# A change to a kernel

A Trainium2 kernel in raw Bass. Each change is traced through the code before it is run; then its result is given, and at the end why.

## The inputs

From the reference program:

~~~python
D_MODEL = 1024
BATCH = 1
SEQ = 256
DEPTH = 2
BLOCK = 128
MLA_HEADS = 8
MLA_NOPE = 64
MLA_ROPE = 32
MLA_V = 64
MLA_Q_RANK = 256
MLA_KV_RANK = 128
ROPE_BASE = 10000.0
CONV_CH = 256
CONV_GROUPS = 4
CONV_WIDTH = 31
SWA_HEADS = 4
SWA_KV_HEADS = 2
SWA_HEAD_DIM = 64
WINDOW = 128
MLA_OUT = MLA_HEADS * MLA_V
SWA_OUT = SWA_HEADS * SWA_HEAD_DIM
D_MIX = MLA_OUT + CONV_CH + SWA_OUT
IN_SPLITS = (MLA_Q_RANK, MLA_KV_RANK, MLA_ROPE, 2 * CONV_CH,
             SWA_HEADS * SWA_HEAD_DIM, SWA_KV_HEADS * SWA_HEAD_DIM, SWA_KV_HEADS * SWA_HEAD_DIM)
D_IN = 256 + 128 + 32 + 512 + 256 + 128 + 128
N_SUBKEYS = 128
N_EXPERTS = N_SUBKEYS * N_SUBKEYS
PEER_HEADS = 8
PEER_QDIM = 256
PEER_TOPK = 16
DN_ALPHA = (2 * DEPTH) ** 0.25
DN_BETA = (8 * DEPTH) ** -0.25
EPS = 1e-6
ADA_SCALE = 0.1
kernel_name = "hybrid_mla_conformer_swa_peer_deepnorm"
_drawn_inputs = setup_inputs
def setup_inputs(seed: int = 0) -> dict:
    key = jax.random.key(seed)
    ks = jax.random.split(key, 32)
    f32 = jnp.float32
    L, D = DEPTH, D_MODEL
    def nrm(k, shape, scale):
        return jax.random.normal(k, shape, f32) * scale
    def gain(k, shape):
        return 1.0 + 0.02 * jax.random.normal(k, shape, f32)
    return {
        "x": nrm(ks[0], (BATCH, SEQ, D), 1.0),
        "c": nrm(ks[1], (BATCH, D), 1.0),
        "w_ada": nrm(ks[2], (L, D, 6 * D), ADA_SCALE * D ** -0.5),
        "b_ada": nrm(ks[3], (L, 6 * D), 0.02),
        "w_in": nrm(ks[4], (L, D, D_IN), D ** -0.5),
        "g_q": gain(ks[5], (L, MLA_Q_RANK)),
        "w_uq": nrm(ks[6], (L, MLA_Q_RANK, MLA_HEADS * (MLA_NOPE + MLA_ROPE)), MLA_Q_RANK ** -0.5),
        "g_kv": gain(ks[7], (L, MLA_KV_RANK)),
        "w_ukv": nrm(ks[8], (L, MLA_KV_RANK, MLA_HEADS * (MLA_NOPE + MLA_V)), MLA_KV_RANK ** -0.5),
        "w_dw": nrm(ks[9], (L, CONV_WIDTH, CONV_CH), CONV_WIDTH ** -0.5),
        "b_dw": nrm(ks[10], (L, CONV_CH), 0.02),
        "g_conv": gain(ks[11], (L, CONV_CH)),
        "b_conv": nrm(ks[12], (L, CONV_CH), 0.02),
        "w_pw": nrm(ks[13], (L, CONV_CH, CONV_CH), CONV_CH ** -0.5),
        "b_pw": nrm(ks[14], (L, CONV_CH), 0.02),
        "sinks": nrm(ks[15], (L, SWA_HEADS), 1.0),
        "w_o": nrm(ks[16], (L, D_MIX, D), DN_BETA * D_MIX ** -0.5),
        "g_ln1": gain(ks[17], (L, D)),
        "b_ln1": nrm(ks[18], (L, D), 0.02),
        "w_pq": nrm(ks[19], (L, D, PEER_HEADS * PEER_QDIM), D ** -0.5),
        "sub_keys": nrm(ks[20], (L, PEER_HEADS, 2, N_SUBKEYS, PEER_QDIM // 2), (PEER_QDIM // 2) ** -0.5),
        "u_tab": nrm(ks[21], (L, N_EXPERTS, D), D ** -0.5),
        "v_tab": nrm(ks[22], (L, N_EXPERTS, D), DN_BETA),
        "g_ln2": gain(ks[23], (L, D)),
        "b_ln2": nrm(ks[24], (L, D), 0.02),
    }
def setup_inputs(seed=0):
    import zlib
    import numpy as np
    out = dict(_drawn_inputs(seed))
    spreads = {}
    factors = {'g_q': 4.278, 'g_kv': 3.329, 'g_conv': 2.699, 'b_conv': 3.123, 'sinks': 5.752}
    for name, (base, spread) in spreads.items():
        noise = np.random.default_rng([zlib.crc32(name.encode()), seed]).standard_normal(out[name].shape)
        drawn = base * np.exp(spread * noise) if base else spread * noise
        out[name] = __import__('jax').numpy.asarray(drawn.astype(out[name].dtype))
    for name, factor in factors.items():
        out[name] = (out[name] * factor).astype(out[name].dtype)
    return out
~~~

## The kernel

This version passes the check below. Parts that the changes do not touch are left out, as marked.

~~~python
import concourse.bass as bass
from concourse import mybir
from concourse.alu_op_type import AluOpType as ALU
from contextlib import ExitStack
F32 = mybir.dt.float32
U32 = mybir.dt.uint32
ACT = mybir.ActivationFunctionType
AX = mybir.AxisListType
P = 128
LAYERS = 2
D = 1024
SEQ = 256
TB = SEQ // P
KC = D // P
Q_RANK, KV_RANK, ROPE, CONV, TAPS = 256, 128, 32, 256, 31
MH, NOPE, MV = 8, 64, 64
# ... lines 17 to 25 left out
PH, PK, TOPK, NSUB = 8, 128, 16, 128
# ... lines 27 to 36 left out
NCAND = sum(na * nb for _, na, nb in RECTS)
TOKS = P // TOPK
RUNS = P // TOKS
QUAD = 32
PER_QUAD = QUAD // TOKS
# ... lines 42 to 45 left out
C_SIN = C_COS + TB * ROPE // 2
C_IOTA = C_SIN + TB * ROPE // 2
C_ONES = C_IOTA + NCAND
C_LOW = C_ONES + P
C_HIGH = C_LOW + TOKS
C_COLUMN = C_HIGH + RUNS
C_PICKROW = C_COLUMN + PER_QUAD * QUAD
C_END = C_PICKROW + 1
Z_IDX, Z_COEF = 0, RUNS
# ... lines 55 to 61 stand in the diff
ADA_CHUNKS = 6 * D // ADA_N
# ... lines 63 to 68 stand in the diff
LAST_SLOT = TURNS * TOPK
def head_of(g):
    o = g % PH
    return o if g // PH % TB == 0 else PH - 1 - o
def wpq_loads():
    held, user, loads = {}, {}, []
    for g in range(TURNS):
        what = (g // (PH * TB), head_of(g))
        b = what[1] % 2
        if held.get(b) != what:
            loads.append((g, what[0], what[1], user.get(b)))
            held[b] = what
        user[b] = g
    return loads
def wpq_count(g):
    b = head_of(g) % 2
# ... lines 85 to 91 stand in the diff
BACK_X = {0: 118, 1: 82, 2: 82, 3: 82}
def gate_slot(m):
    return (m + 1) * PH * TOPK - (1 if m < BLOCKS - 1 else 20)
def bank_uses():
    uses = []
    def use(slot, *names):
        uses.extend((slot, name) for name in names)
    for l in range(LAYERS):
        for c in range(ADA_CHUNKS):
            use(ada_slot(l, c), ("ad", l, c))
            use(ada_slot(l, c) + 1.25, ("as", l, c))
    for m in range(BLOCKS):
        l, t = divmod(m, TB)
        b = BASE[m]
        for rel, names in ((5, "xa"), (6, "xb"), (8, "p0 p1 p2"), (24, "ra rb" if l else ""), (25, "sq sk"),
                           (27, "cn"), (28, "glu" if t else "glu wd"), (30, "q0 q1"), (31, "kv0 kv1"),
                           (36, "hq0 hq1"), (37, "hk0 hk1"), (39, "s0 s1 s2"), (41, "s3 s4 s5" if t else ""),
                           (46, "pt0 pt1 pt2"), (48, "pt3 pt4 pt5" if t else ""), (51, "o0 o1"),
                           (53, "ot0 ot1"), (56, "cr"), (58, "pw"), (59, "g0 g1"), (61, "w0 w1"), (79, "na nb"),
                           (SK_SLOT.get(m, 0), "" if t else "sk0 sk1 sk2 sk3"),
# ... lines 112 to 114 left out
    return [name for _, name in sorted(uses, key=lambda u: u[0])]
def in_slot_order(*jobs):
    ahead = [[next(job), n, job] for n, job in enumerate(jobs)]
    def upto(slot):
        while ahead:
            first = min(ahead, key=lambda a: (a[0], a[1]))
            if first[0] > slot:
                break
            try:
                first[0] = next(first[2])
            except StopIteration:
                ahead.remove(first)
    return upto
# ... lines 128 to 136 left out
def build(nc, x, c, w_ada, b_ada, w_in, g_q, w_uq, g_kv, w_ukv, w_dw, b_dw, g_conv, b_conv, w_pw,
          b_pw, sinks, w_o, g_ln1, b_ln1, w_pq, sub_keys, u_tab, v_tab, g_ln2, b_ln2, consts, out):
    ctx = ExitStack()
    with ctx:
        def sb(name, shape, dt=F32):
            return ctx.enter_context(nc.sbuf_tensor(name, shape, dt))
        cst = sb("cst", [P, C_END])
        ring = sb("ring", [P, UR + VR, D])
        xs = sb("xs", [P, TB, D])
        h = sb("h", [P, TB, D])
# ... lines 147 to 153 stand in the diff
        vrows = sb("vrows", [P, TB, MH, MV])
        vs = sb("vs", [P, TB, SKV * SD])
        ksT = sb("ksT", [P, SKV, SEQ])
        rows3 = sb("rows3", [P, AH * 2 * P])
        hc = sb("hc", [P, CC, PAD + P])
        rowbuf = sb("rowbuf", [P, ADA_N])
        cdiag = sb("cdiag", [P, DIAGS, P])
        modc = sb("modc", [P, LAYERS, COLS_B])
        colT = sb("colT", [P, LAYERS * (COLS_B + 4 * KC)])
        lift = sb("lift", [P, KC])
        ccol = sb("ccol", [P, KC])
        cpad = sb("cpad", [P, 2, P])
# ... lines 166 to 203 left out
        place = sb("place", [P, 2, RUNS, QUAD])
# ... lines 205 to 215 left out
        column_mask = cst[:, C_COLUMN:C_COLUMN + PER_QUAD * QUAD].rearrange("p (s m) -> p s m", s=PER_QUAD)
        def view(t, lo, *shape):
            n = 1
            for d in shape:
                n *= d
            ap = t[:, lo:lo + n]
            if len(shape) == 2:
                return ap.rearrange("p (a b) -> p a b", a=shape[0])
            if len(shape) == 3:
                return ap.rearrange("p (a b c) -> p a b c", a=shape[0], b=shape[1])
            return ap
        def rows(ap, parts, shape):
            return ap[0:parts].rearrange("p (a b) -> p a b", a=shape)
        def over(ap, n):
# ... lines 230 to 236 stand in the diff
        wukv = view(small, 1536, MH * (NOPE + MV))
        wpw = view(small, 2560, CC, CONV)
        raw_b, raw_ln = skT[0:LAYERS * COLS_B, 0, :], skT[0:4 * LAYERS * KC, 1, :]
        pT = view(win, 0, AH, 2, P)
        qrows = view(win, 3072, MH, QK)
        krows = view(win, 3840, MH, QK)
        qTh = view(win, 4608, MH, P)
        qsT = view(win, 5632, SH, P)
        cqT = view(win, 6144, 2, P)
        ckvT = view(win, 6400, P)
        crow = view(win, 6528, CONV)
        hnT = view(win, 6784, CC, P)
        sk_raw = view(win, 0, 2 * PH, PK)
        last_rows = view(win, 0, 2, D)
        S = view(rows3, 0, AH, 2 * P)
        proj = view(rows3, 0, O_VS)
        mixjunk = view(rows3, 1536, 512)
        rT = view(rows3, 2048, KC, P)
# ... lines 255 to 264 stand in the diff
        use_of = {name: u for u, name in enumerate(order)}
        def mcol(l, part, k):
            return modc[:, l, part * KC + k:part * KC + k + 1]
        def ln_cols(which, l):
            lo = LAYERS * COLS_B + (which * LAYERS + l) * KC
            return colT[:, lo:lo + KC]
        def ln_col(which, l, k):
            return ln_cols(which, l)[:, k:k + 1]
        def run_of(k):
            return PER_QUAD * (k % (P // QUAD)) + k // (P // QUAD)
        def conv_step(j):
            return j // CC, j % CC
        XN_ORDER = [(1, 0), (1, 1), (2, 0), (1, 2), (2, 1), (1, 3), (2, 2), (2, 3)]
# ... lines 278 to 284 stand in the diff
        u_used gelu_out coef_ready coef_turned place_ready v_used y_made y_out out_ready out_stored""".split()
        s = {n: ctx.enter_context(nc.semaphore(n)) for n in names}
        u_in = [ctx.enter_context(nc.semaphore(f"u_in{i}")) for i in range(UR)]
        v_in = [ctx.enter_context(nc.semaphore(f"v_in{i}")) for i in range(VR)]
        def full(eng, name):
            eng.wait_ge(s["bank_full"], use_of[name] + 1)
            return SHARED[use_of[name] % 3]
        def out_of(name):
            return s[f"bank_out{use_of[name] % 3}"]
        def taken(eng, name):
            eng.wait_ge(out_of(name), use_of[name] // 3 + 1)
        block = ctx.enter_context(nc.Block())
        u_flat = u_tab.rearrange("l e d -> (l e) d")
        v_flat = v_tab.rearrange("l e d -> (l e) d")
# ... lines 299 to 315 stand in the diff
                sp.dma_start(wukv, w_ukv[l]).then_inc(got, 16)
                sp.dma_start(wpw, w_pw[l].rearrange("(k p) n -> p k n", p=P)).then_inc(got, 16)
                sp.dma_start(wdraw[0:1, :], b_dw[l:l + 1, :]).then_inc(got, 16)
                sp.dma_start(wdraw[1:1 + TAPS, :], w_dw[l]).then_inc(got, 16)
                sp.dma_start(cols[:, 0:2], g_q[l].rearrange("(k p) -> p k", p=P), allow_slow_non_contiguous=True).then_inc(got, 16)
                sp.dma_start(cols[:, 2:3], g_kv[l].rearrange("(k p) -> p k", p=P), allow_slow_non_contiguous=True).then_inc(got, 16)
                for j, w in enumerate((g_conv, b_conv, b_pw)):
                    sp.dma_start(cols[:, 3 + 2 * j:5 + 2 * j], w[l].rearrange("(k p) -> p k", p=P),
                                 allow_slow_non_contiguous=True).then_inc(got, 16)
                sp.dma_start(sinkb[:, :], sinks[l:l + 1, :].to_broadcast([P, SH])).then_inc(got, 16)
            def startup():
                yield BASE[0]
                sp.dma_start(cst[:, :], consts).then_inc(s["consts_in"], 16)
                sp.dma_start(ccol[:, :], c.rearrange("b (k p) -> p (b k)", p=P), allow_slow_non_contiguous=True).then_inc(s["c_in"], 16)
                ada_load(0, 0)
                sp.dma_start(raw_b, b_ada.rearrange("l (j p) -> (l j) p", p=P)).then_inc(s["rows_in"], 16)
                for j, w in enumerate((g_ln1, b_ln1, g_ln2, b_ln2)):
# ... lines 333 to 361 stand in the diff
                for k in range(WIN_SLOTS):
                    win_load(m, k)
                for k in range(WIN_SLOTS, KC):
                    yield BASE[m] + 9 + 2 * (k - WIN_SLOTS)
                    sp.wait_ge(s["win_used"], 3 * m + k - WIN_SLOTS + 1)
                    win_load(m, k)
            def second_layer():
# ... lines 369 to 387 stand in the diff
                    sp.dma_start(last_rows[:, j, :], w[1:2, :].to_broadcast([P, D])).then_inc(s["ln_in"], 16)
            def query_weights():
                for g, l, hd, last in wpq_loads():
                    if last is not None:
                        yield TOPK * (last - 3) + 13
                        sp.wait_ge(s["q_made"], last + 1)
                        wpq_load(l, hd)
            def stores():
                for t in range(TB):
# ... lines 397 to 405 stand in the diff
        def _(pool):
            def gather_u(g, k):
                n = g * TOPK + k
                if k == 0:
                    pool.wait_ge(s["idx_ready"], g + 1)
                if n >= UR:
                    pool.wait_ge(s["u_used"], n - UR + 1)
# ... lines 413 to 416 left out
            def gather_v(g, k):
# ... lines 418 to 420 left out
                if n >= VR:
                    pool.wait_ge(s["v_used"], n - VR + 1)
                nc.gpsimd.indirect_dma_start(
                    out=ring[:, UR + n % VR, :], out_offset=None, in_=v_flat,
                    in_offset=bass.IndirectOffsetOnAxis(ap=vidx[:, g % 2, run_of(k):run_of(k) + 1], axis=0)
                ).then_inc(v_in[n % VR], 16)
            full(pool, ("ad", 0, ADA_CHUNKS - 1))
# ... lines 428 to 434 left out
        def _(act):
# ... lines 436 to 438 left out
            def normalise(to, src, st):
# ... lines 440 to 443 left out
                return f(to, src, ACT.Identity, scale=st[:, 2:3], bias=st[:, 3:4])
            def modulation(l):
                for k in range(ADA_CHUNKS):
                    yield ada_slot(l, k) + 0.75
                    if k:
                        full(act, ("as", l, k - 1))
                    bank = full(act, ("ad", l, k))
                    copy(rowbuf[:, :], bank[:, :]).then_inc(out_of(("ad", l, k)), 1)
            def second_norm(m, b):
                t = m % TB
                last = m == BLOCKS - 1
                if not last:
# ... lines 456 to 458 left out
                    copy(h[:, t, 512:D], Y[1][:, :]).then_inc(s["y_out"], 1)
# ... lines 460 to 466 left out
            def mixing(m, b):
                l, t = divmod(m, TB)
                cut = slice(t * P, (t + 1) * P)
                for half, name in enumerate(("xa", "xb")):
                    yield b + 6 + half
                    act.wait_ge(s["cols_ready"], 4 * l + 1)
                    bank = full(act, (name, m))
                    for k in range(4):
                        kk = 4 * half + k
                        e = f(hT[:, kk, cut], bank[:, k * P:(k + 1) * P], ACT.Identity,
                              scale=mcol(l, SC1, kk), bias=mcol(l, SH1, kk))
                    if l:
                        for k in range(4):
                            kk = 4 * half + k
                            e = f(rT[:, kk, :], bank[:, k * P:(k + 1) * P], ACT.Identity,
                                  scale=ln_col(G_LN2, l - 1, kk), bias=ln_col(B_LN2, l - 1, kk))
# ... lines 483 to 498 left out
                if l:
                    yield b + 24.5
                    for n, name in enumerate(("ra", "rb")):
# ... lines 502 to 507 left out
                for q, (lo, n) in enumerate(((O_CQ, Q_RANK), (O_CKV, KV_RANK))):
# ... lines 509 to 514 left out
                copy(ksT[0:SD, :, cut], rows(bank[:, 0:2 * P], SD, 2)).then_inc(out_of(("sk", m)), 1)
                yield b + 28
                act.wait_ge(s["small_in"], 16 * SMALL_LOADS * (l + 1))
# ... lines 518 to 531 left out
                taken(act, ("wd", TB * l))
# ... lines 533 to 555 left out
                def heads_out(what, to):
                    for n in range(2):
                        bank = full(act, (f"{what}{n}", m))
                        copy(to[0:QK, 4 * n:4 * n + 4, :], rows(bank, QK, 4)).then_inc(out_of((f"{what}{n}", m)), 1)
                for d in range(33, 52):
# ... lines 561 to 564 left out
                    if d == 38:
                        heads_out("hk", kTh[:, :, cut])
# ... lines 567 to 574 left out
                    if d == 47 or (d == 49 and t):
                        for n in range(3) if d == 47 else range(3, 6):
                            bank = full(act, (f"pt{n}", m))
                            if t:
                                to = pT[:, 2 * n:2 * n + 2, :, :].rearrange("p a b c -> p (a b c)")
                                e = copy(to, bank[:, :])
# ... lines 581 to 586 left out
                copy(hT[:, 0:4, cut], rows(bank, P, 4)).then_inc(out_of(("ot0", m)), 1)
                bank = full(act, ("ot1", m))
                copy(hT[:, 6:8, cut], rows(bank[:, 0:2 * P], P, 2)).then_inc(out_of(("ot1", m)), 1)
# ... lines 590 to 599 left out
                bank = full(act, ("pw", m))
                for n in range(CC):
                    e = f(hT[:, 4 + n, cut], bank[:, n * P:(n + 1) * P], ACT.Identity, bias=cols[:, 7 + n:8 + n])
                e.then_inc(out_of(("pw", m)), 1)
# ... lines 604 to 614 left out
                act.wait_ge(s["cols_ready"], 4 * l + 3)
                banks = [full(act, ("na", m)), full(act, ("nb", m))]
                for kk in range(KC):
                    e = f(hT[:, kk, cut], banks[kk // 4][:, kk % 4 * P:(kk % 4 + 1) * P], ACT.Identity,
                          scale=mcol(l, SC2, kk), bias=mcol(l, SH2, kk))
                e.then_inc(s["h2T_out"], 1)
                for kk in range(KC):
                    e = f(rT[:, kk, :], banks[kk // 4][:, kk % 4 * P:(kk % 4 + 1) * P], ACT.Identity,
                          scale=ln_col(G_LN1, l, kk), bias=ln_col(B_LN1, l, kk))
                    if kk % 4 == 3:
                        e.then_inc(out_of(("na" if kk < 4 else "nb", m)), 1)
# ... lines 626 to 629 left out
                for rel, pair, to in sorted(back, key=lambda e: e[0]):
                    yield b + rel
                    for n, name in enumerate(pair):
                        bank = full(act, (name, m))
                        copy(to[:, t, n * 512:(n + 1) * 512], bank[:, :]).then_inc(out_of((name, m)), 1)
# ... lines 635 to 658 left out
            f(ccol[:, :], ccol[:, :], ACT.Silu).then_inc(s["cs_ready"], 1)
# ... lines 660 to 663 left out
            upto = in_slot_order(modulation(0), mixing(0, BASE[0]), mixing(1, BASE[1]), modulation(1),
# ... lines 665 to 682 left out
        def _(dve):
            v = nc.vector
            chain = Chain(dve, s["dve_chain"])
            def statistics(src, n, st, at, done):
                parts = max(1, n // 512)
                for q in range(parts):
                    cut = slice(q * (n // parts), (q + 1) * (n // parts))
# ... lines 690 to 697 left out
            def modulation(l):
# ... lines 699 to 706 left out
                for k in range(ADA_CHUNKS):
# ... lines 708 to 722 left out
                    if k in (3, 5, 9, 11):
                        chain.sync()
                        dve.sem_inc(s["cols_ready"], 1)
            def second_norm(m, b):
# ... lines 727 to 733 left out
                else:
                    dve.wait_ge(s["y_made"], m + 1)
                    for n in range(2):
                        cut = slice(n * 512, (n + 1) * 512)
# ... lines 738 to 753 left out
            def mixing(m, b):
                l, t = divmod(m, TB)
                xt, ht = xs[:, t, :], h[:, t, :]
                half = ROPE // 2
# ... lines 758 to 775 left out
                sin = cst[:, C_SIN + t * half:C_SIN + (t + 1) * half]
                k1 = proj[:, O_KR:O_KR + half]
                k2 = proj[:, O_KR + half:O_KR + ROPE]
                for q, (a_, b_) in enumerate(((k1, cos), (k2, sin), (k1, sin), (k2, cos))):
                    chain(v.tensor_tensor(krot[:, q, :], a_, b_, ALU.mult))
                taken(dve, ("q1", m))
                q1 = qrows[:, :, NOPE:NOPE + half]
                q2 = qrows[:, :, NOPE + half:QK]
                tmp = [rows(mixjunk[:, q * MH * half:(q + 1) * MH * half], P, MH) for q in range(4)]
                for q, (a_, b_) in enumerate(((q1, cos), (q2, sin), (q1, sin), (q2, cos))):
# ... lines 786 to 792 left out
                chain(v.tensor_copy(krows[:, :, NOPE:NOPE + half], over(krot[:, 0, :], MH)))
                v.tensor_copy(krows[:, :, NOPE + half:QK], over(krot[:, 2, :], MH)).then_inc(s["rope_ready"], 1)
# ... lines 795 to 808 left out
                dve.wait_ge(s["small_in"], 16 * SMALL_LOADS * (l + 1))
# ... lines 810 to 827 left out
                bank = full(dve, ("o1", m))
                v.tensor_tensor(rows(ht[:, 512:768], P, SH), rows(bank[:, 0:256], P, SH), each(rinv[:, MH:AH], SD),
                                ALU.mult).then_inc(out_of(("o1", m)), 1)
# ... lines 831 to 840 left out
                for n in range(2):
                    cut = slice(n * 512, (n + 1) * 512)
                    bank = full(dve, (f"w{n}", m))
                    v.scalar_tensor_tensor(ht[:, cut], grow[:, cut], 1.0, bank[:, :], ALU.add, ALU.mult
                                           ).then_inc(out_of((f"w{n}", m)), 1)
                taken(dve, ("w0", m))
                taken(dve, ("w1", m))
# ... lines 848 to 850 left out
                statistics(xt, D, stat, 14, s["ln_stats"])
            def picks(g, part):
# ... lines 853 to 874 left out
                elif part == 3:
                    chain(v.tensor_scalar(topf[:, 0, :], topf[:, 0, :], float(NSUB), float(NEXP * (g // (PH * TB))),
# ... lines 877 to 889 left out
                elif part < 7:
                    lo = (part - 5) * (TOPK // 2)
                    cut = slice(lo, lo + TOPK // 2)
                    chain(v.tensor_tensor(eq, each(posf[:, cut], NCAND), over(iota_row, TOPK // 2), ALU.is_equal))
# ... lines 894 to 896 left out
                    chain(v.tensor_reduce(eidf[:, cut], eq, AX.X, ALU.add))
# ... lines 898 to 903 left out
            def pairs(to, of):
                lo = 0
                for a, na, nb in RECTS:
                    chain(v.tensor_tensor(rows(to[:, lo:lo + na * nb], P, na), each(of[:, 0, a:a + na], nb),
                                          over(of[:, 1, 0:nb], na), ALU.add))
                    lo += na * nb
            def product(g, k):
# ... lines 911 to 914 left out
                v.scalar_tensor_tensor(ring[:, n % UR, :], ring[:, n % UR, :], 1.0, h[:, g // PH % TB, :], ALU.mult,
# ... lines 916 to 932 left out
            def placements(g):
                dve.wait_ge(s["coef_turned"], g + 1)
                for q in range(P // QUAD):
                    lo = q * PER_QUAD
                    e = v.tensor_tensor(place[:, g % 2, lo:lo + PER_QUAD, :], column_mask,
                                        each(Z_BANK[:, Z_COEF + lo:Z_COEF + lo + PER_QUAD], QUAD), ALU.mult)
# ... lines 939 to 941 left out
            chain(v.memset(cpad[:, :, :], 0.0))
            chain.sync()
            for n in range(2):
                v.tensor_copy(cpad[:, n, 0:QUAD], ccol[:, n * (KC - 1):n * (KC - 1) + 1].to_broadcast([P, QUAD])
                              ).then_inc(s["cpad_ready"], 1)
            dve.wait_ge(s["cols_out"], 1)
            upto = in_slot_order(modulation(0), mixing(0, BASE[0]), mixing(1, BASE[1]), modulation(1),
                                 second_norm(0, BASE[2]), mixing(2, BASE[2]), second_norm(1, BASE[3]), mixing(3, BASE[3]),
                                 second_norm(2, (BLOCKS - 1) * P), second_norm(3, LAST_SLOT))
            for i in range(-2, TURNS):
                for k in range(TOPK):
# ... lines 953 to 958 left out
                    upto(i * TOPK + k)
# ... lines 960 to 963 left out
            upto(LAST_SLOT + P)
        @block.tensor
        def _(pe):
            mm = nc.tensor.matmul
# ... lines 968 to 976 left out
            def filled(e):
                e.then_inc(s["bank_full"], 1)
            def spread(l, part, names):
                for n, name in enumerate(names):
                    bank = fill(name)
                    for k in range(4):
                        e = mm(bank[:, k * P:(k + 1) * P], mcol(l, part, 4 * n + k).to_broadcast([P, P]), ident,
                               start=True, stop=True)
                    filled(e)
            def turned(names, src):
                for n, name in enumerate(names):
                    bank = fill(name)
                    for k in range(4):
                        e = tr(bank[:, k * P:(k + 1) * P], src(4 * n + k), ident)
                    filled(e)
            def modulation(l):
# ... lines 993 to 1007 stand in the diff
                    bank = fill(("as", l, k))
                    taken(pe, ("ad", l, k))
                    for q in range(ADA_C):
                        e = mm(bank[:, q:q + 1], rowbuf[:, q * P:(q + 1) * P], pick_rows, start=True, stop=True)
                    filled(e)
            def gate(m):
                l = m // TB
                yield gate_slot(m)
                pe.wait_ge(s["cols_ready"], 4 * l + 4)
                spread(l, GT2, (("l0", m), ("l1", m)))
            def mixing(m, b):
                l, t = divmod(m, TB)
                cut = slice(t * P, (t + 1) * P)
                for half, name in enumerate(("xa", "xb")):
                    yield b + 5 + half
                    if l == 0:
                        pe.wait_ge(s["x_in"], 16)
                    else:
                        pe.wait_ge(s["xn_out"], xn_count(2, m - TB))
                    bank = fill((name, m))
                    for k in range(4):
                        kk = 4 * half + k
                        e = tr(bank[:, k * P:(k + 1) * P], xs[:, t, kk * P:(kk + 1) * P], ident)
                    filled(e)
                for k in range(KC):
# ... lines 1033 to 1035 left out
                    if k == 0:
                        banks = [fill((f"p{n}", m)) for n in range(3)]
                    slot = k % WIN_SLOTS
                    pe.wait_ge(s[f"win_in{slot}"], 16 * (2 * m + k // WIN_SLOTS + 1 if slot < 3 else m + 1))
                    for n in range(3):
                        e = mm(banks[n][:, 0:PROJ_N], hT[:, k, cut], win_w[slot][:, n * PROJ_N:(n + 1) * PROJ_N],
                               start=k == 0, stop=k == KC - 1)
                        if k == KC - 1:
                            filled(e)
                    if k < KC - WIN_SLOTS:
                        e.then_inc(s["win_used"], 1)
                if l:
                    yield b + 24
                    turned((("ra", m), ("rb", m)), lambda kk: rT[:, kk, :])
# ... lines 1050 to 1055 left out
                filled(e)
# ... lines 1057 to 1059 left out
                filled(e)
# ... lines 1061 to 1065 left out
                filled(e)
# ... lines 1067 to 1071 left out
                filled(e)
                pe.wait_ge(s["small_in"], 16 * SMALL_LOADS * (l + 1))
                if t == 0:
# ... lines 1075 to 1077 left out
                    filled(e)
                yield b + 30
                taken(pe, ("cn", m))
                for n in range(2):
                    bank = fill((f"q{n}", m))
                    for k in range(2):
                        e = mm(bank[:, 0:4 * QK], cqT[:, k, :], wuq[:, k, n * 4 * QK:(n + 1) * 4 * QK],
                               start=k == 0, stop=k == 1)
                    filled(e)
                yield b + 31
                for n in range(2):
                    bank = fill((f"kv{n}", m))
                    filled(mm(bank[:, :], ckvT, wukv[:, n * 512:(n + 1) * 512], start=True, stop=True))
                def taps(j0, j1):
                    for j in range(j0, min(j1, CONV_STEPS)):
                        k, n = conv_step(j)
                        q = CONV_STEPS * m + j
                        if j == 0:
# ... lines 1096 to 1098 left out
                            mm(CV_BANK[:, 0:CONV], ones[0:1, :], wdraw[0:1, :], start=True, stop=False)
                        pe.wait_ge(s["diag_ready"], q + 1)
                        mm(CV_BANK[:, n * P:(n + 1) * P], hc[:, n, k:k + P], cdiag[:, q % DIAGS, :],
                           start=False, stop=False).then_inc(s["diag_used"], 1)
                        if j == CONV_STEPS - 1:
                            mm(CV_BANK[:, 0:CONV], zero_row, any_row[:, 0:CONV], start=False, stop=True
                               ).then_inc(s["conv_made"], 1)
                def head_scores(a, to):
# ... lines 1107 to 1109 left out
                    return mm(to, q_, k_, start=True, stop=True)
                for d in range(31, 53):
                    yield b + d
                    if d == 36:
# ... lines 1114 to 1116 left out
                        for n in range(2):
# ... lines 1118 to 1120 left out
                            filled(e)
                    if d == 37:
                        for n in range(2):
# ... lines 1124 to 1126 left out
                            filled(e)
                    if d == 39 or (d == 41 and t):
# ... lines 1129 to 1131 left out
                        for n in range(3) if d == 39 else range(3, 6):
# ... lines 1133 to 1136 left out
                            filled(e)
                    if d == 46 or (d == 48 and t):
                        if d == 46:
                            pe.wait_ge(s["exp_out"], m + 1)
                        for n in range(3) if d == 46 else range(3, 6):
                            bank = fill((f"pt{n}", m))
                            for a in range(4):
                                src = S[:, 2 * n + a // 2, a % 2 * P:(a % 2 + 1) * P] if t else S[:, 4 * n + a, P:2 * P]
                                e = tr(bank[:, a * P:(a + 1) * P], src, ident)
                            filled(e)
                    if d == 51:
                        for n in range(3, 6) if t else range(3):
                            taken(pe, (f"pt{n}", m))
                        for part, heads in (("o0", range(MH)), ("o1", range(MH, AH))):
                            bank = fill((part, m))
                            for a in heads:
                                to = bank[:, (a - heads[0]) * MV:(a - heads[0] + 1) * MV]
                                for kb in range(0 if t else 1, 2):
# ... lines 1155 to 1157 left out
                                    e = mm(to, pT[:, a, kb, :], val, start=kb == 0 or t == 0, stop=kb == 1)
                            filled(e)
                    taps(3 * (d - 31), 3 * (d - 30))
                yield b + 53
                taken(pe, ("o1", m))
# ... lines 1163 to 1166 left out
                filled(e)
# ... lines 1168 to 1170 left out
                filled(e)
# ... lines 1172 to 1176 left out
                filled(e)
                yield b + 58
                taken(pe, ("cr", m))
                bank = fill(("pw", m))
                for n in range(CC):
                    for k in range(CC):
                        e = mm(bank[:, n * P:(n + 1) * P], wpw[:, k, n * P:(n + 1) * P], hnT[:, k, :],
                               start=k == 0, stop=k == CC - 1)
                filled(e)
# ... lines 1186 to 1195 stand in the diff
                        taken(pe, ("ot1", m))
# ... lines 1197 to 1205 stand in the diff
                yield b + 79
                pe.wait_ge(s["xn_out"], xn_count(1, m))
                turned((("na", m), ("nb", m)), lambda kk: xs[:, t, kk * P:(kk + 1) * P])
                if SK_SLOT.get(m) == 80:
                    yield b + 80
                    keys(m)
                def back_x():
                    taken(pe, ("nb", m))
                    taken(pe, ("na", m))
                    turned((("rc", m), ("rd", m)), lambda kk: rT[:, kk, :])
                def back_h():
                    pe.wait_ge(s["h2T_out"], m + 1)
                    turned((("ha", m), ("hb", m)), lambda kk: hT[:, kk, cut])
# ... lines 1219 to 1221 left out
            def keys(m):
                pe.wait_ge(s["skr_in"], 16 * (m // TB + 1))
                if m:
                    pe.wait_ge(s["s_made"], PH * m)
                for n in range(4):
                    bank = fill((f"sk{n}", m))
                    for k in range(4):
                        e = tr(bank[:, k * P:(k + 1) * P], sk_raw[:, 4 * n + k, :], ident)
                    filled(e)
            def query_products(g, ks):
# ... lines 1232 to 1236 left out
                t = g // PH % TB
                for k in ks:
                    e = mm(Q_BANK[:, 0:2 * PK], hT[:, k, t * P:(t + 1) * P], wpq_w[head_of(g) % 2][:, k, :],
                           start=k == 0, stop=k == KC - 1)
                if ks[-1] == KC - 1:
# ... lines 1242 to 1247 left out
            def query_scores(g):
                pe.wait_ge(s["qT_out"], g + 1)
                if g % (PH * TB) == 0:
                    for n in range(4):
                        taken(pe, (f"sk{n}", g // PH))
                for q in range(2):
                    e = mm(Q_BANK[:, q * P:(q + 1) * P], qT2[:, q, :], skT[:, head_of(g) * 2 + q, :], start=True, stop=True)
                e.then_inc(s["s_made"], 1)
            def turn_index(g):
# ... lines 1257 to 1261 left out
                mm(Z_BANK[:, Z_IDX:Z_IDX + RUNS], spread_idx[:, :, :].rearrange("p a k -> p (a k)"), high_mask,
                   start=True, stop=True).then_inc(s["idx_turned"], 1)
            def turn_coef(g):
                pe.wait_ge(s["coef_ready"], g + 1)
                pe.wait_ge(s["vidx_ready"], g + 1)
                mm(Z_BANK[:, Z_COEF:Z_COEF + RUNS], spread_coef[:, :, :].rearrange("p a k -> p (a k)"), high_mask,
                   start=True, stop=True).then_inc(s["coef_turned"], 1)
            def weigh(g, ks):
                for k in ks:
                    pe.wait_ge(v_in[k % VR], 16 * ((g * TOPK + k) // VR + 1))
                if ks[0] == 0:
                    pe.wait_ge(s["place_ready"], g + 1)
                for n in range(2):
                    for k in ks:
                        lo = QUAD * (run_of(k) // PER_QUAD)
                        e = mm(Y[n][lo:lo + QUAD, :], place[:, g % 2, run_of(k), :],
                               ring[:, UR + k % VR, n * 512:(n + 1) * 512],
                               start=False, stop=False, tile_position=(0, lo))
                        if n == 1:
                            e.then_inc(s["v_used"], 1)
            def clear_sums(m):
# ... lines 1283 to 1286 left out
                for n in range(2):
                    mm(Y[n][:, :], zero_row, any_row, start=True, stop=False)
            def close_sums():
                for n in range(2):
                    e = mm(Y[n][:, :], zero_row, any_row, start=False, stop=True)
# ... lines 1292 to 1295 left out
            n = 4 * LAYERS * KC
# ... lines 1297 to 1299 left out
            upto = in_slot_order(modulation(0), modulation_columns(0), mixing(0, BASE[0]), mixing(1, BASE[1]),
                                 modulation(1), modulation_columns(1), gate(0), mixing(2, BASE[2]), gate(1), mixing(3, BASE[3]), gate(2), gate(3))
            for i in range(-3, TURNS):
# ... lines 1303 to 1306 left out
                for k in range(TOPK):
                    if i >= 0 and k % 2:
                        weigh(i, (k - 1, k))
                    upto(i * TOPK + k)
# ... lines 1311 to 1321 left out
def shape_constants(np):
# ... lines 1323 to 1329 left out
    half = ROPE // 2
    inv = (1.0 / (np.float32(10000.0) ** (np.arange(0, ROPE, 2, dtype=np.float32) / np.float32(ROPE)))).astype(np.float32)
    for t in range(TB):
        ang = (np.arange(t * P, (t + 1) * P, dtype=np.float32)[:, None] * inv[None, :]).astype(np.float32)
        k[:, C_COS + t * half:C_COS + (t + 1) * half] = np.cos(ang)
        k[:, C_SIN + t * half:C_SIN + (t + 1) * half] = np.sin(ang)
# ... lines 1336 to 1339 left out
    m = np.arange(QUAD)[None, :]
    for q in range(PER_QUAD):
        k[:, C_COLUMN + q * QUAD:C_COLUMN + (q + 1) * QUAD] = TOKS * q + i // TOPK == m
    k[:, C_PICKROW:C_PICKROW + 1] = i % QUAD == 0
    return k
_INS = ["x", "c", "w_ada", "b_ada", "w_in", "g_q", "w_uq", "g_kv", "w_ukv", "w_dw", "b_dw", "g_conv", "b_conv",
        "w_pw", "b_pw", "sinks", "w_o", "g_ln1", "b_ln1", "w_pq", "sub_keys", "u_tab", "v_tab", "g_ln2", "b_ln2"]
def kernel(**inputs):
# ... lines 1348 to 1360 left out
    args.append(nc.dram_tensor("out_0", (1, SEQ, D), _mybir.dt.float32, kind="ExternalOutput").ap())
# ... lines 1362 to 1364 left out
~~~

## The check

Each version is built for the chip and then run in the instruction-level simulator with its race detector on. The run must end, and the outputs must be finite and agree with the reference within bounds. A version can fail by a data race, a semaphore race, a deadlock, NaN or inf, wrong values, a read of memory that it has not written, or a refusal by the build. The simulator fills memory that was never written with NaN and refuses most reads of bytes that still belong to an earlier tile. The race detector takes semaphore waits and drains, with what follows from them, as order. Queue order serves between TensorE's matmuls and transposes, except in the row-tile case below; on another engine it does not order a compute instruction's write after an earlier compute instruction's read, whatever the distance. It also counts as data races, when nothing orders them, two engines on one PSUM bank and 32-partition quadrant, reads included; two matmuls from different row tiles of one tiling mode into one bank and quadrant; and two Pool instructions in which different Q7 cores both read or both write the same 16 partitions, the cores being counted from each operand's start partition. A wait on an engine's compute instruction covers its earlier compute instructions. Most reads of SBUF or PSUM bytes last written under another tensor's name are refused, padding included.

## Change 1, to the kernel above

~~~diff
--- before.py
+++ after.py
@@ -55,7 +55,7 @@
 BLOCKS = LAYERS * TB
 TURNS = BLOCKS * PH
 UR = 4
-VR = 4
+VR = 8
 PICK_PARTS = 8
 SMALL_LOADS = 11
 ADA_N = 512
@@ -63,6 +63,8 @@
 ADA_C = ADA_N // P
 COLS_B = 6 * KC
 WIN_SLOTS = 5
+WO_SLOTS = 4
+WO_ORDER = (0, 1, 2, 3, 6, 7, 4, 5)
 DIAGS = 8
 CONV_STEPS = CC * TAPS
 BASE = (-140, 0, PH * TOPK, 2 * PH * TOPK)
@@ -85,7 +87,7 @@
     return sum(1 for load in wpq_loads() if load[2] % 2 == b and load[0] <= g)
 def ada_slot(l, c):
     if l:
-        return 90 + 3 * c
+        return 85 + 4.2 * c if c < 10 else (214, 225)[c - 10]
     return BASE[0] + (0, 1, 2, 3, 28.5, 33.5, 38.5, 44.5, 49.5, 54.5, 59.5, 75.5)[c]
 SK_SLOT = {0: 76, 2: 80}
 BACK_H = {0: 109, 1: 83, 2: 83, 3: 83}
@@ -147,7 +149,7 @@
         hT = sb("hT", [P, KC, SEQ])
         wpq = sb("wpq", [P, 2, KC * 2 * PK])
         skT = sb("skT", [P, 2 * PH, NSUB])
-        wo = sb("wo", [P, KC * D])
+        wo = sb("wo", [P, WO_SLOTS * D])
         win = sb("win", [P, WIN_SLOTS * D_IN])
         small = sb("small", [P, 1536 + 1024 + 512])
         kTh = sb("kTh", [P, MH, SEQ])
@@ -230,7 +232,7 @@
             return ap.unsqueeze(1).to_broadcast([P, n, ap.shape[1]])
         def each(ap, n):
             return ap.unsqueeze(2).to_broadcast([P, ap.shape[1], n])
-        wo_w = view(wo, 0, KC, D)
+        wo_w = [view(wo, j * D, D) for j in range(WO_SLOTS)]
         win_w = [view(win, j * D_IN, D_IN) for j in range(WIN_SLOTS)]
         wpq_w = [wpq[:, b, :].rearrange("p (k n) -> p k n", k=KC) for b in range(2)]
         wuq = view(small, 0, 2, MH * QK)
@@ -255,10 +257,16 @@
         grow = view(rows3, 0, D)
         eq = view(junk, 0, TOPK // 2, NCAND)
         ring_all = ring[:, :, :].rearrange("p s n -> p (s n)")
-        wo_halves = [view(wo, b * KC * ADA_N, KC, ADA_N) for b in range(2)]
-        ring_halves = [view(ring_all, b * KC * ADA_N, KC, ADA_N) for b in range(2)]
-        def ada_buffer(l, c):
-            return ring_halves[c % 2] if l == 0 and c >= 2 else wo_halves[c % 2]
+        half_n = KC // 2 * ADA_N
+        ada_places = [view(ring_all, b * half_n, KC // 2, ADA_N) for b in range(6)] + \
+            [view(wo, b * half_n, KC // 2, ADA_N) for b in range(2)]
+        def ada_place(l, c, half):
+            if l:
+                return 6 + half, c + 2
+            if c == 3:
+                return 6 + half, 1
+            n = c - (c > 3)
+            return n % 3 * 2 + half, n // 3 + 1
         pb = [ctx.enter_context(nc.psum_tensor(f"pb{i}", [P, 512], F32)) for i in range(8)]
         Y, Q_BANK, Z_BANK, CV_BANK, SHARED = pb[0:2], pb[2], pb[3], pb[4], pb[5:8]
         order = bank_uses()
@@ -278,7 +286,8 @@
         def xn_count(which, m):
             return XN_ORDER.index((which, m)) + 1
         names = """dve_chain act_chain consts_in c_in x_in cs_ready rows_in cols_made cols_out cpad_ready
-        ada_in0 ada_in1 ada_in2 ada_in3 cols_ready win_in0 win_in1 win_in2 win_in3 win_in4 win_used small_in wo_in
+        ada_in0 ada_in1 ada_in2 ada_in3 ada_in4 ada_in5 ada_in6 ada_in7 cols_ready win_in0 win_in1 win_in2 win_in3 win_in4 win_used small_in
+        wo_in0 wo_in1 wo_in2 wo_in3 wo_used
         ln_in skr_in wpq_in0 wpq_in1 bank_full bank_out0 bank_out1 bank_out2 rms_sums rms_inverse rms_out
         glu_ready rope_ready max_ready exp_out diag_ready diag_used conv_made conv_stats crow_out ln_stats xn_out h2T_out
         q_made q_out qT_made qT_out s_made s_out picks_ready gate_out idx_ready idx_spread idx_turned vidx_ready
@@ -299,17 +308,29 @@
         @block.sync
         def _(sp):
             def ada_load(l, c):
-                to = 2 * (l == 0 and c >= 2) + c % 2
-                sp.dma_start(ada_buffer(l, c), w_ada[l].rearrange("(k p) n -> p k n", p=P)[:, :, c * ADA_N:(c + 1) * ADA_N]
-                             ).then_inc(s[f"ada_in{to}"], 16)
+                for half in range(2):
+                    to, _ = ada_place(l, c, half)
+                    rows_ = slice(half * (D // 2), (half + 1) * (D // 2))
+                    src = w_ada[l, rows_, c * ADA_N:(c + 1) * ADA_N].rearrange("(k p) n -> p k n", p=P)
+                    sp.dma_start(ada_places[to], src).then_inc(s[f"ada_in{to}"], 16)
             def win_load(m, k):
                 sp.dma_start(win_w[k % WIN_SLOTS], w_in[m // TB, k * P:(k + 1) * P, :]
                              ).then_inc(s[f"win_in{k % WIN_SLOTS}"], 16)
             def wpq_load(l, hd):
                 src = w_pq[l].rearrange("(k p) n -> p k n", p=P)[:, :, hd * 2 * PK:(hd + 1) * 2 * PK]
                 sp.dma_start(wpq_w[hd % 2], src).then_inc(s[f"wpq_in{hd % 2}"], 16)
-            def wo_load(l):
-                sp.dma_start(wo_w, w_o[l].rearrange("(k p) n -> p k n", p=P)).then_inc(s["wo_in"], 16)
+            def wo_load(m, j):
+                sp.dma_start(wo_w[j % WO_SLOTS], w_o[m // TB, WO_ORDER[j] * P:(WO_ORDER[j] + 1) * P, :]
+                             ).then_inc(s[f"wo_in{j % WO_SLOTS}"], 16)
+            def output_weights(m, slot, after):
+                yield slot
+                full(sp, after)
+                for j in range(WO_SLOTS):
+                    wo_load(m, j)
+                for j in range(WO_SLOTS, KC):
+                    yield BASE[m] + 62 + 2 * (j - WO_SLOTS)
+                    sp.wait_ge(s["wo_used"], WO_SLOTS * m + j - WO_SLOTS + 1)
+                    wo_load(m, j)
             def small_load(l):
                 got = s["small_in"]
                 sp.dma_start(wuq, w_uq[l].rearrange("(k p) n -> p k n", p=P)).then_inc(got, 16)
@@ -333,29 +354,28 @@
                     n = LAYERS * KC
                     sp.dma_start(raw_ln[j * n:(j + 1) * n, :], w.rearrange("l (k p) -> (l k) p", p=P)
                                  ).then_inc(s["rows_in"], 16)
-                ada_load(0, 1)
-                ada_load(0, 2)
-                ada_load(0, 3)
+                for k in range(1, 4):
+                    ada_load(0, k)
                 sp.dma_start(xs[:, :, :], x[0].rearrange("(t p) d -> p t d", p=P)).then_inc(s["x_in"], 16)
                 for k in range(WIN_SLOTS):
                     win_load(0, k)
                 small_load(0)
-                full(sp, ("ad", 0, 2))
-                ada_load(0, 4)
-                full(sp, ("ad", 0, 3))
-                ada_load(0, 5)
-                wo_load(0)
+                for k in range(4, 7):
+                    full(sp, ("ad", 0, k - 4))
+                    ada_load(0, k)
                 for k in range(WIN_SLOTS, KC):
                     sp.wait_ge(s["win_used"], k - WIN_SLOTS + 1)
                     win_load(0, k)
                 for hd in range(2):
                     wpq_load(0, hd)
-                for k in range(6, ADA_CHUNKS):
-                    full(sp, ("ad", 0, k - 2))
+                for k in range(7, ADA_CHUNKS):
+                    yield ada_slot(0, k - 3) + 0.5
+                    full(sp, ("ad", 0, k - 3))
                     ada_load(0, k)
-                    if k == 9:
-                        full(sp, ("o1", 0))
-                        sp.dma_start(sk_raw, sub_keys[0].rearrange("h q n d -> n (h q) d")).then_inc(s["skr_in"], 16)
+            def first_keys():
+                yield BASE[0] + 52
+                full(sp, ("o1", 0))
+                sp.dma_start(sk_raw, sub_keys[0].rearrange("h q n d -> n (h q) d")).then_inc(s["skr_in"], 16)
             def input_weights(m, slot, after):
                 yield slot
                 full(sp, after)
@@ -369,19 +389,19 @@
                 yield 77
                 full(sp, ("w1", 1))
                 ada_load(1, 0)
-                ada_load(1, 1)
                 taken(sp, ("w1", 1))
                 small_load(1)
-                for k in range(2, ADA_CHUNKS):
-                    yield ada_slot(1, k - 2) + 1
-                    full(sp, ("ad", 1, k - 2))
+                for k in range(1, 10):
+                    yield ada_slot(1, k - 1) + 1
+                    full(sp, ("ad", 1, k - 1))
                     ada_load(1, k)
-                yield ada_slot(1, ADA_CHUNKS - 1) + 1
-                full(sp, ("ad", 1, ADA_CHUNKS - 1))
-                wo_load(1)
                 yield BASE[2] + 53
                 full(sp, ("o1", 2))
                 sp.dma_start(sk_raw, sub_keys[1].rearrange("h q n d -> n (h q) d")).then_inc(s["skr_in"], 16)
+                for k in range(10, ADA_CHUNKS):
+                    yield BASE[2] + 77 if k == 10 else ada_slot(1, k - 1) + 1
+                    full(sp, ("w1", 2) if k == 10 else ("ad", 1, k - 1))
+                    ada_load(1, k)
                 yield BASE[3] + 90
                 full(sp, ("pw", 3))
                 for j, w in enumerate((g_ln2, b_ln2)):
@@ -397,9 +417,13 @@
                     yield LAST_SLOT if t else (BLOCKS - 1) * P + 10
                     sp.wait_ge(s["out_ready"], t + 1)
                     sp.dma_start(out[0, t * P:(t + 1) * P, :], xs[:, t, :]).then_inc(s["out_stored"], 16)
-            upto = in_slot_order(startup(), input_weights(1, -62, ("sk3", 0)), query_weights(), second_layer(),
-                                 input_weights(2, BASE[2] - 20, ("pw", 1)), input_weights(3, BASE[3] - 20, ("sk3", 2)),
-                                 stores())
+            upto = in_slot_order(startup(), output_weights(0, BASE[0] + 20, ("ad", 0, 3)), first_keys(),
+                                 input_weights(1, -62, ("sk3", 0)), query_weights(),
+                                 output_weights(1, 30, ("w1", 0)), second_layer(),
+                                 input_weights(2, BASE[2] - 20, ("pw", 1)),
+                                 output_weights(2, BASE[2] + 33, ("ad", 1, 9)),
+                                 input_weights(3, BASE[3] - 20, ("sk3", 2)),
+                                 output_weights(3, BASE[3] + 30, ("ad", 1, ADA_CHUNKS - 1)), stores())
             upto(LAST_SLOT)
             sp.wait_ge(s["out_stored"], 16 * TB)
         @block.gpsimd
@@ -993,15 +1017,18 @@
                 for k in range(ADA_CHUNKS):
                     yield ada_slot(l, k)
                     bank = fill(("ad", l, k))
-                    b = 2 * (l == 0 and k >= 2) + k % 2
-                    pe.wait_ge(s[f"ada_in{b}"], 16 * ((k // 2 + (k < 2)) if l == 0 else k // 2 + 2))
-                    w = ada_buffer(l, k)
-                    mm(bank[:, :], cpad[:, 0, :], w[:, 0, :], start=True, stop=False)
-                    for kk in range(1, KC - 1):
+                    for kk in range(KC):
+                        if kk % 4 == 0:
+                            place_, held = ada_place(l, k, kk // 4)
+                            pe.wait_ge(s[f"ada_in{place_}"], 16 * held)
+                        w = ada_places[place_][:, kk % 4, :]
                         q = kk % 4 * QUAD
-                        mm(bank[q:q + QUAD, :], ccol[:, kk:kk + 1].to_broadcast([P, QUAD]), w[:, kk, :],
-                           start=False, stop=False, tile_position=(0, q))
-                    filled(mm(bank[:, :], cpad[:, 1, :], w[:, KC - 1, :], start=False, stop=True))
+                        if kk in (0, KC - 1):
+                            e = mm(bank[:, :], cpad[:, kk // 4, :], w, start=kk == 0, stop=kk == KC - 1)
+                        else:
+                            mm(bank[q:q + QUAD, :], ccol[:, kk:kk + 1].to_broadcast([P, QUAD]), w,
+                               start=False, stop=False, tile_position=(0, q))
+                    filled(e)
             def modulation_columns(l):
                 for k in range(ADA_CHUNKS):
                     yield ada_slot(l, k) + 1.25
@@ -1186,10 +1213,11 @@
                 yield b + 59
                 pe.wait_ge(s["cols_ready"], 4 * l + 2)
                 spread(l, GT1, (("g0", m), ("g1", m)))
-                for j, k in enumerate((0, 1, 2, 3, 6, 7, 4, 5)):
+                for j, k in enumerate(WO_ORDER):
                     yield b + 61 + 2 * j
+                    slot = j % WO_SLOTS
+                    pe.wait_ge(s[f"wo_in{slot}"], 16 * (2 * m + j // WO_SLOTS + 1))
                     if j == 0:
-                        pe.wait_ge(s["wo_in"], 16 * (l + 1))
                         taken(pe, ("ot0", m))
                         banks = [fill((f"w{n}", m)) for n in range(2)]
                     if j == 4:
@@ -1197,9 +1225,12 @@
                     if j == 6:
                         taken(pe, ("pw", m))
                     for n in range(2):
-                        e = mm(banks[n][:, :], hT[:, k, cut], wo_w[:, k, n * 512:(n + 1) * 512], start=j == 0, stop=j == KC - 1)
+                        e = mm(banks[n][:, :], hT[:, k, cut], wo_w[slot][:, n * 512:(n + 1) * 512],
+                               start=j == 0, stop=j == KC - 1)
                         if j == KC - 1:
                             filled(e)
+                    if j < KC - WO_SLOTS:
+                        e.then_inc(s["wo_used"], 1)
                 if SK_SLOT.get(m) == 76:
                     yield b + 76
                     keys(m)
~~~

### Trace

**Step 1. Hunks.**
- `VR` goes 4 to 8, so `ring` has 12 slots and `v_in` has 8 semaphores.
- `WO_SLOTS` and `WO_ORDER` are new.
- `ada_slot(1, c)` becomes 85 + 4.2c for c < 10, then 214 and 225. This moves uses of the three shared PSUM banks.
- `wo` shrinks to 4·D, and `wo_w` becomes a list of four slots.
- `ada_places` has eight half-chunk buffers, six in `ring` and two in `wo`. `ada_place` gives index and load count.
- Semaphores: `ada_in4..7`, `wo_in0..3` and `wo_used` are added; `wo_in` goes.
- SP: `ada_load` is split in halves, `wo_load(m, j)` and `output_weights` are new, and `startup`, `first_keys`, `second_layer` and the job list are rearranged.
- PE: the modulation loop waits per half; the output projection waits per slot and increments `wo_used`.

**Step 2. Space and shapes.** `ring` grows by 4·4096 = 16384 bytes per partition and `wo` shrinks by 4·4096, so the net change is zero. `half_n` = 4·512 = 2048 floats. Six of them make 12288 = 12·1024, exactly `ring`; two make 4096, exactly `wo`. The source `w_ada[l, rows_, ...]` has 512 rows, giving [128, 4, 512], the shape of a place. `wo_load` moves [128, 1024] into a [128, 1024] view. Semaphores grow by 4 + 4 + 4 = 12. The Trainium skill's overview gives 256, and the printed list is far below that.

**Step 3. Layer 0 places and counts.** c = 0, 1, 2 use places 0-1, 2-3, 4-5 with count 1. c = 3 uses 6-7, count 1. c = 4 has n = 3: places 0-1, count 2. c = 7 has n = 6: 0-1, count 3. c = 11 has n = 10: 10 % 3 = 1, places 2-3, count 4. Is a place overwritten before it is read? Loads 4 to 6 follow `full(sp, ("ad", 0, k - 4))`, meaning chunks 0, 1, 2 on the same places. Loads 7 to 11 follow `("ad", 0, k - 3)`: 7 after 4, 10 after 7, 11 after 8. `bank_full` is incremented by the chunk's last matmul, and the TensorE page says matmuls complete in program order, so all eight reads are over. PE also waited for each half's full 16, so no two DMAs share a semaphore in flight.

**Step 4. Ring handed to gathers.** The places cover the V slots too. Can a gather land on chunk 11? Pool begins with `full(pool, ("ad", 0, ADA_CHUNKS - 1))`, after every layer 0 read. Layer 1 chunks are never in `ring`. That ordering holds.

**Step 5. VR = 8.** `gather_v` writes `UR + n % VR` and signals `v_in[n % VR]`. `weigh` reads slot `k % VR` and expects `16 * ((g * TOPK + k) // VR + 1)`. Since 16 is a multiple of 8, n % 8 = k % 8. For g = 0, k = 9: slot 1, count 32, second load. For g = 31, k = 15: n = 511, slot 7, count 16·64, the last. Reuse of n = 8 waits `v_used` ≥ 1, and increments come on the n == 1 matmul in k order, after the n == 0 matmul read the same slot. A larger ring only weakens the gather's wait.

**Step 6. New modulation loop on PE.** kk = 0 waits for half 0 and kk = 4 for half 1. `cpad[:, kk // 4, :]` is 0 at kk = 0 and 1 at kk = 7, as before. kk = 4 goes to quadrant 0 with `ccol` column 4, matching row block 4. `e` at the end is kk = 7 with `stop`, so `filled(e)` marks the right instruction. The small matmuls differ only in column tile, with a 128-row contraction.

**Step 7. Sharing of `wo`.** In order of slots:
- Chunk (0, 3) fills both halves; `output_weights(0)` at -120 waits for `("ad", 0, 3)`.
- `output_weights(1)` at 30 waits `("w1", 0)`, PE slot -65.
- `ada_load(1, 0)` at 77 waits `("w1", 1)`. Loads 1 to 9 each wait for the preceding chunk.
- `output_weights(2)` at 161 waits `("ad", 1, 9)`, slot 122.8.
- Chunk 10 at 205 waits `("w1", 2)`, PE slot 203; chunk 11 waits `("ad", 1, 10)`.
- `output_weights(3)` at 286 waits `("ad", 1, 11)`, slot 225.

`w1` is filled at j = 7, after both column halves of every slot. Layer 1 counts are c + 2: place 6 has received one load before, so c = 0 is its second and c = 11 its thirteenth. Every owner change has a wait.

**Step 8. `wo_in` and `wo_used`.** PE waits `16 * (2 * m + j // WO_SLOTS + 1)`: m = 0, j = 0 gives 16, j = 4 gives 32; m = 1, j = 0 gives 48; m = 3, j = 7 gives 128, equal to eight loads. The refill of j = 4 waits `4m + 1`, incremented on the n = 1 matmul of j = 0; four increments per m match. `WO_ORDER` gives row block 6 at j = 4 behind `taken ot1` and block 4 at j = 6 behind `taken pw`, the old pairing.

**Step 9. Can SP block itself?** First block: `win_used` 1 to 3 needs `cols_ready` 1, hence chunks 0 to 3, all issued earlier. At -111, -106, -101, -95 and -90 SP loads chunks 7 to 11; PE wants chunk 7 at -95.5 and chunk 11 at -64.5. The -78 refill waits for PE at -79, whose earlier chunk 10 (slot -80.5) was issued at -95. `first_keys` at -88 waits for `o1` at -89; that also ends the `pT` reads under `sk_raw`. Later refills at 62, 190 and 318 follow PE at 61, 189 and 317. Each of these waits names PE work whose printed loads were issued before.

**Step 10. Shared bank order.** Does PE still fill in the order of `bank_uses`? Layer 1 uses fall at 85, 86.25, 89.2, 90.45 and on to 122.8, 124.05, then 214, 215.25, 225, 226.25. Neighbours are m = 1 back copies at 82 and 83, the gate at 127, `xa` at 133, m = 2 back copies at 210 and 211, and the gate at 255. No ties appear, and both sides compute the same float.

**Step 11. Fractional slots.** For 93.4, 97.6, 114.4 and 118.6, ACT's +0.75 and PE's +1.25 round to the same `upto` step, where formerly they differed. PE then waits for ACT in that step. A cycle needs ACT to wait, before that `upto`, on PE work issued after it. ACT's main loop (lines 665-682) is left out, so that is not decided; printed lines show no cycle.

**Step 12. Later readers of the columns.** `cols_ready` 5 to 7 come from chunks 3, 5 and 9, at most near 124, before m = 2 needs them. Count 8 now comes near 226; its first printed reader is `gate(2)` at 383. `rowbuf` is rewritten only after `full(act, ("as", l, k - 1))`; for (1, 0) the filled bank already follows (0, 11)'s columns on PE.

**Step 13. Weighing.** No fault was found. The riskiest new access is the layer 1 chunk written over `wo` between projections, closed by `full(sp, ("w1", 2) if k == 10 else ("ad", 1, k - 1))` and the `after` waits of `output_weights`. What remains is a stall from the tighter slots of step 11. The forecast is a pass.

Verdict before the run: it passes the check (chance of passing: 85 in 100).

### Result

The version passed the check.

## Why change 1 passed

A near version deadlocked:

~~~text
DeadlockException: Deadlock detected!
simulate(): machine quiescent with 9 timeline(s) still parked — deadlock:
  Core 0: PE waits for ACT, ACT waits for PE.
  Core 0: PE is stuck at I-11733 (EventSemaphore, just before kernel.py:1027): bank_out0 (Sem136) is 43 and must be >= 44. ACT I-5199 (TensorCopy, kernel.py:475) would add 1, but ACT is stuck at it; 36 more instructions would add to it.
  Core 0: ACT is stuck at I-5199 (TensorCopy, kernel.py:475): bank_full (Sem135) is 129 and must be >= 133. PE I-11742 (Matmult, kernel.py:1027) would add 1, but comes 8 instructions after I-11733, where PE is stuck; 108 more instructions would add to it.
[cut]
~~~

From that version to this one:

~~~diff
--- before.py
+++ after.py
@@ -88,5 +88,5 @@
 def ada_slot(l, c):
     if l:
-        return (84, 94, 104, 114, 123, 130, 137, 144, 151, 158, 214, 225)[c]
+        return 85 + 4.2 * c if c < 10 else (214, 225)[c - 10]
     return BASE[0] + (0, 1, 2, 3, 28.5, 33.5, 38.5, 44.5, 49.5, 54.5, 59.5, 75.5)[c]
 SK_SLOT = {0: 76, 2: 80}
~~~

The three `SHARED` banks were the easy place to break. At `BASE[2] + 8` = 136, `banks = [fill((f"p{n}", m)) for n in range(3)]` opens all three, and they are filled only at `k == KC - 1`. A chunk issued in between waits for a bank that PE itself must first finish.

The near version put chunk (1, 6) at slot 137. Counting `bank_uses` there gives 24 layer 0 uses, 44 for m = 0, 45 for m = 1, two for `gate(0)`, 12 for six layer 1 chunks and two for `xa xb`, which is 129. So p0, p1, p2 are uses 129 to 131 and ("ad", 1, 6) is use 132. That is the message: `bank_full` stands at 129, PE needs `bank_out0` 132 // 3 = 44, and ACT needs `bank_full` 133. The stuck ACT copy is likely `copy(rowbuf[:, :], bank[:, :])`.

Here `return 85 + 4.2 * c if c < 10 else (214, 225)[c - 10]` ends the first ten at 122.8, with columns at 124.05, before 136. The last two come at 214 and 225, between m = 2's output projection (189 to 203) and m = 3's projection, which opens at 264. The earlier 90 + 3c, ending at 123, kept clear too. The rule comes from the code.

On a chip. No chip run of this version is shown, and a pass in the simulator leaves that open.

The trace in hindsight. The forecast was right. Step 10 decided most: it lists the layer 1 slots and their neighbours and tests fill order. It does not ask which fills stay open across several slots. It never names p0, p1, p2, whose hold on all three banks is the real danger; its slot figures nevertheless show the ten chunks done by 124.05 and the others at 214 and later. Step 9 follows SP's waits but not PE waiting on banks that PE itself holds open. Step 11 rested on ACT's left-out main loop; the pass settles that the tighter slots cause no cycle in the simulator. It also settles steps 7 and 8: the `wo` hand-overs and `wo_used` counts ran without a race or a stall there.

To carry over. When a change moves work that fills banks from a small shared rotation, list the spans in which earlier fills stay open, and check that no moved fill, nor a fill that follows it, falls where the bank whose turn it is in the rotation is held by an accumulation that the same engine has yet to finish.
